# A change to a kernel

A Trainium2 kernel in raw Bass. Each change is traced through the code before it is run; then its result is given, and at the end why.

## The inputs

From the reference program:

~~~python
D_MODEL = 2048
BATCH = 1
SEQ = 512
DEPTH = 1
GRID_W = 64
CTX_LEN = 256
D_MIX = D_MODEL
D_FOURIER = D_MIX // 2
N_FOURIER_GROUPS = 4
FOURIER_GROUP = D_FOURIER // N_FOURIER_GROUPS
D_LRU = D_MIX - D_FOURIER
N_LRU_HEADS = 8
LRU_HEAD = D_LRU // N_LRU_HEADS
LRU_CONV = 4
LRU_C = 8.0
D_FF = 5632
FFN_CONV = 3
N_MOD = 6
EPS = 1e-6
POS_BASE = 10000.0
kernel_name = "hybrid_fourier_rglru_dit_block"
_drawn_inputs = setup_inputs
def setup_inputs(seed: int = 0) -> dict:
    key = jax.random.key(seed)
    ks = jax.random.split(key, 32)
    f32 = jnp.float32
    nrm = lambda k, shape, s: jax.random.normal(k, shape, f32) * s
    u = jax.random.uniform(ks[16], (DEPTH, 2, D_LRU), f32, 0.9, 0.999)
    a_base = u ** (1.0 / LRU_C)
    lam = jnp.log(a_base) - jnp.log1p(-a_base)
    return {
        "x": nrm(ks[0], (BATCH, SEQ, D_MODEL), 1.0),
        "c": nrm(ks[1], (BATCH, D_MODEL), 1.0),
        "ctx": nrm(ks[2], (BATCH, CTX_LEN, D_MODEL), 1.0),
        "c_ctx": nrm(ks[3], (D_MODEL,), 1.0),
        "w_ada": nrm(ks[4], (DEPTH, D_MODEL, N_MOD * D_MODEL), 0.5 * D_MODEL ** -0.5),
        "b_ada": nrm(ks[5], (DEPTH, N_MOD * D_MODEL), 0.01),
        "g_mix_pre": 1.0 + nrm(ks[6], (DEPTH, D_MODEL), 0.02),
        "g_mix_post": 1.0 + nrm(ks[7], (DEPTH, D_MODEL), 0.02),
        "g_ffn_pre": 1.0 + nrm(ks[8], (DEPTH, D_MODEL), 0.02),
        "g_ffn_post": 1.0 + nrm(ks[9], (DEPTH, D_MODEL), 0.02),
        "w_in": nrm(ks[10], (DEPTH, D_MODEL, D_FOURIER + 2 * D_LRU), D_MODEL ** -0.5),
        "conv_lru_w": nrm(ks[11], (DEPTH, LRU_CONV, D_LRU), LRU_CONV ** -0.5),
        "conv_lru_b": nrm(ks[12], (DEPTH, D_LRU), 0.01),
        "w_rec_gate": nrm(ks[13], (DEPTH, 2, N_LRU_HEADS, LRU_HEAD, LRU_HEAD), LRU_HEAD ** -0.5),
        "b_rec_gate": nrm(ks[14], (DEPTH, 2, D_LRU), 0.01),
        "w_in_gate": nrm(ks[15], (DEPTH, 2, N_LRU_HEADS, LRU_HEAD, LRU_HEAD), LRU_HEAD ** -0.5),
        "b_in_gate": nrm(ks[17], (DEPTH, 2, D_LRU), 0.01),
        "lru_lambda": lam,
        "w_fourier": nrm(ks[18], (DEPTH, N_FOURIER_GROUPS, FOURIER_GROUP, FOURIER_GROUP), FOURIER_GROUP ** -0.5),
        "b_fourier": nrm(ks[19], (DEPTH, D_FOURIER), 0.01),
        "w_out": nrm(ks[20], (DEPTH, D_MIX, D_MODEL), D_MIX ** -0.5),
        "w_up": nrm(ks[21], (DEPTH, D_MODEL, 2 * D_FF), D_MODEL ** -0.5),
        "conv_ffn_w": nrm(ks[22], (DEPTH, FFN_CONV, 2 * D_FF), FFN_CONV ** -0.5),
        "conv_ffn_b": nrm(ks[23], (DEPTH, 2 * D_FF), 0.01),
        "w_down": nrm(ks[24], (DEPTH, D_FF, D_MODEL), D_FF ** -0.5),
    }
def setup_inputs(seed=0):
    import zlib
    import numpy as np
    out = dict(_drawn_inputs(seed))
    spreads = {}
    factors = {'ctx': 5.817,
     'b_ada': 4.136,
     'g_mix_pre': 7.998,
     'g_mix_post': 8.0,
     'g_ffn_pre': 24.392,
     'g_ffn_post': 31.977,
     'conv_lru_b': 8.0,
     'b_rec_gate': 64.0,
     'b_in_gate': 64.0,
     'b_fourier': 64.0,
     'conv_ffn_b': 49.079}
    for name, (base, spread) in spreads.items():
        noise = np.random.default_rng([zlib.crc32(name.encode()), seed]).standard_normal(out[name].shape)
        drawn = base * np.exp(spread * noise) if base else spread * noise
        out[name] = __import__('jax').numpy.asarray(drawn.astype(out[name].dtype))
    for name, factor in factors.items():
        out[name] = (out[name] * factor).astype(out[name].dtype)
    return out
~~~

## The kernel

This version passes the check below. Parts that the changes do not touch are left out, as marked.

~~~python
from contextlib import ExitStack
import numpy as np
import concourse.bass as bass
from concourse import mybir
F32 = mybir.dt.float32
F32R = mybir.dt.float32r
ALU = mybir.AluOpType
ACT = mybir.ActivationFunctionType
ds = bass.ds
P = 128
D = 2048
KT = D // P
# ... lines 13 to 18 left out
FT = 5632 // P
CH = 4
UNIT = 8 * P
# ... lines 22 to 26 left out
for _h in range(2, 8):
    _n = SLOT0 + 4 * (_h - 2)
    UX[_h], UG[_h] = ((_n, _n + 1), (_n + 2, _n + 3)) if _h > 2 else ((_n + 2, _n + 3), (_n, _n + 1))
UF = [SLOT0 + 4 * 6 + 2 * n for n in range(2 * GROUPS)]
OUT_H = {}
for _m in range(4):
    OUT_H[_m] = (UF[-1] + 2 + _m, UF[-1] + 6 + _m)
for _m in range(4, KT):
    OUT_H[_m] = (UF[-1] + 10 + 2 * (_m - 4), UF[-1] + 11 + 2 * (_m - 4))
FIRST = 3
FFN0 = OUT_H[KT - 1][1] + 1
# ... lines 38 to 67 stand in the diff
UNITS = LAST_DOWN + KT // 2
KEPT = 4
H = L // 2
# ... lines 71 to 73 left out
WSUM = {UP[_p] + _w: 4 * (_p - CH) + _w for _p in range(CH, FT) for _w in range(4)}
NSUM = 3 * 2 * P
ASIDE = 16
SLOT, BEFORE, TURN = [], [], []
for _n in range(UNITS):
    SLOT.append(_n % RING)
# ... lines 80 to 86 left out
for _n in range(UNITS):
    COUNT[_n] = _n + 1 - sum(_d <= _n for _d in DOWN_TILE)
AFTER_OUT = {0: (), 1: (), 2: (OUT_H[4][1],), 3: OUT_H[5]}
for _m in range(4, KT):
# ... lines 91 to 100 left out
EARLY = 8
STRIPS_AT = {OUT_H[4][1]: (0, 1)}
for _i in range(2, EARLY):
# ... lines 104 to 106 left out
for _q in range(len(COLS) * KT):
    _s = _q % ASLOTS if _q < FFN_ADA * KT else 0
    _before = [_j for _j in range(_q) if ADA_RING[_j][0] == _s]
    ADA_RING.append((_s, len(_before) + 1, _before[-1] if _before else -1))
AFTER_H2 = {1: (FFN0 + 3,), 3: (FFN0 + 4,), 5: (FFN0 + 5,), 7: (FFN0 + 6,), 8: (FFN0 + 7,), 11: (FFN0 + 8,), 12: (FFN0 + 9,), 14: (FFN0 + 10,),
            15: (FFN0 + 11,)}
CROSS_AT = ((), (), (), (), (0, 1), (2, 3), (4, 5), (6, 7), (8,), (9,), (10,), (11,), (12,), (13,), (14,), ())
ADA_SLOT = (4, 4, 4, 4, 0, 4, 4, 4)
ADA_FREE = (0, 1, 2, 0, 3, 5, 6)
SUM_AFTER = {7: 2, 11: 3}
# ... lines 117 to 124 stand in the diff
                  ("g_ffn_pre", KT), ("g_ffn_post", KT), ("lam", 2 * HEADS), ("b_fourier", 8), ("lru_conv_w", 4 * HEADS),
                  ("lru_conv_b", HEADS), ("gate_b", 4 * HEADS)):
    PAR[_name] = (NPAR, _n)
    NPAR += _n
LATE = {}
NCONV = NLATE = 0
for _name, _n in (("ffn_conv_w", 3 * 2 * FT), ("ffn_conv_b", 2 * FT), ("row_pos", 8 * (L // GRID)), ("col_pos", 8 * GRID)):
    LATE[_name] = (NLATE, _n)
    NLATE += _n
    if _name == "ffn_conv_b":
        NCONV = NLATE
# ... lines 136 to 144 left out
def build(nc, x1_d, acc_d, x_t, ctx_t, par_d, late_d, stream, ada0, adabg, gates_d, tabs_d, wf_d, out_t):
    ctx = ExitStack()
    with ctx:
# ... lines 148 to 151 left out
        def twice(stack, raw, name, shape):
            with ExitStack() as s:
                first = sbuf(s, raw, shape)
# ... lines 155 to 244 left out
        with ExitStack() as s:
# ... lines 246 to 253 left out
            act_hi = sbuf(s, "act_hi", [P, CH, L], F32R)
            act_lo = sbuf(s, "act_lo", [P, CH, L], F32R)
        ss2 = up_sum[:, 0:L]
# ... lines 257 to 263 stand in the diff
            i = n - UNITS + KEPT
            return x0[:, 2 * i:2 * i + 2, :].rearrange("p k l -> p (k l)")
        def hi_unit(n):
            if n < UNITS - KEPT:
                return w_hi[:, at_slot(n)]
            i = n - UNITS + KEPT
            return h_hi[:, 2 * i:2 * i + 2, :].rearrange("p k l -> p (k l)")
        def lo_unit(n):
            if n < UNITS - KEPT:
                return w_lo[:, at_slot(n)]
            i = n - UNITS + KEPT
# ... lines 275 to 278 left out
        quarters_of = acc[:, :].rearrange("p (q four l) -> p q four l", four=4, l=H)
        t_lo_of = t_lo[:, :].rearrange("p (q four l) -> p q four l", four=4, l=H)
        def t_of(q, i):
            if (q, i) == (KICK, 2):
# ... lines 283 to 289 stand in the diff
            return (late_raw if k < KT // 2 else x0)[:, KT // 2 + k % 8, :]
        def x1_two(k):
            at = KT // 2 + k % 8
            return (late_raw if k < KT // 2 else x0)[:, at:at + 2, H:L]
        def last_square_home(i):
# ... lines 295 to 297 left out
            return cg[:, (i - SPLIT) // 2 % 2, ds(i % 2 * H, H)]
# ... lines 299 to 309 left out
        def strip_raw(i):
            if i < EARLY:
                return acc[:, ds((12 + 2 * (i % 2)) * L, 2 * L)]
            first = KT // 2 + 2 * ((i - EARLY) % 4)
# ... lines 314 to 317 left out
        bank = [ctx.enter_context(nc.psum_tensor(f"bank{i}", [P, 512], F32)) for i in range(8)]
# ... lines 319 to 322 left out
        tile_moved = [sem(f"tile_moved{i}") for i in range(4)]
        x1_kept, x1_in_again = sem("x1_kept"), sem("x1_in_again")
        blocks_summed, t_made, t_rounded, t_ready = sem("blocks_summed"), sem("t_made"), sem("t_rounded"), sem("t_ready")
        first_copied, sum_g, sum_v = sem("first_copied"), sem("sum_g"), sem("sum_v")
# ... lines 327 to 330 left out
        hi_done, lo_done, unit_used, down_done = sem("hi_done"), sem("lo_done"), sem("unit_used"), sem("down_done")
# ... lines 332 to 364 left out
        seed_g, seed_v, conv_g, conv_v = sem("seed_g"), sem("seed_v"), sem("conv_g"), sem("conv_v")
        ffn_gelu, ffn_prod, ffn_round, ffn_split = (sem(n) for n in ("ffn_gelu", "ffn_prod", "ffn_round", "ffn_split"))
        tail_scaled, out_pool = sem("tail_scaled"), sem("out_pool")
        x1_summed, out_copied = sem("x1_summed"), sem("out_copied")
        down_added, out_ready, stored = sem("down_added"), sem("out_ready"), sem("stored")
        def raw_sem(n):
            return (raw_in[SLOT[n]], 16 * TURN[n]) if n < UNITS - KEPT else (kept_in[n - UNITS + KEPT], 16)
        def used(n):
            if n in DOWN_TILE:
                return down_done, DOWN_TILE[n]
            return unit_used, COUNT[n]
        def positions(x, tables, k, n):
            first = NCONV if tables is pos0 else 0
            piece = x[:, k:k + n, :].rearrange("p k (r c) -> p k r c", c=GRID)
            if k < KT // 2:
                rows = L // GRID
                pos = lcol(tables, "row_pos", rows * k, rows * n, first).rearrange("p (k r o) -> p k r o", k=n, o=1)
            else:
                pos = lcol(tables, "col_pos", GRID * (k - KT // 2), GRID * n, first).rearrange("p (k o c) -> p k o c", k=n, o=1)
# ... lines 384 to 388 left out
        UF_BANK = [0, 1, 3, 2, 4, 0, 1, 3]
        M_BANK, P_BANK, Y_BANK = (6, 7), (5, 2), ((5, 2), (6, 7))
        OUT_BANK = (0, 1, 3, 4)
# ... lines 392 to 397 stand in the diff
            def load_unit(n):
                if n >= UNITS - KEPT:
# ... lines 400 to 406 stand in the diff
                sp.dma_start(ada0_raw[:, u % A0SLOTS, :], ada0[u]).then_inc(a0_in[u % A0SLOTS], 16)
            sp.dma_start(x0[:, 0:4, :], x_t[:, 0:4, :]).then_inc(quarter_in[0], 16)
            sp.dma_start(pos0[:, :], late_d[:, NCONV:NLATE]).then_inc(pos_in, 16)
            sp.dma_start(par[:, :], par_d).then_inc(par_in, 16)
            for i in range(1, 4):
                sp.dma_start(x0[:, 4 * i:4 * i + 4, :], x_t[:, 4 * i:4 * i + 4, :]).then_inc(quarter_in[i], 16)
            for i in range(2):
                sp.dma_start(c0[:, 8 * i:8 * i + 8, :], ctx_t[:, 8 * i:8 * i + 8, :]).then_inc(c_in[i], 16)
# ... lines 415 to 420 left out
            for h in range(HEADS):
                if h > 0:
                    sp.wait_ge(gates_done, 2 * h)
                sp.dma_start(g_raw[:, :], gates_d[h]).then_inc(gate_in, 16)
                for n in range(SLOT0 + 4 * h + 4, SLOT0 + 4 * h + 8):
                    load_unit(n)
            def load_strip(i):
                if i > 1:
                    sp.wait_ge(strip_used, i - 1)
                sp.dma_start(strip_raw(i), adabg[STRIPS * KT + i]).then_inc(strip_in[i % 2], 16)
            def load_sums():
                sp.wait_ge(*used(LAST_DOWN - 1))
                for i in range(4):
                    sp.wait_ge(tile_moved[i], 16 + 16 * (TILES // 4))
                for i in range(4):
                    sp.dma_start(acc[:, ds(4 * i * L, 4 * L)].rearrange("p (k l) -> p k l", k=4), acc_d[:, 4 * i:4 * i + 4, :]).then_inc(quarter_in[i], 16)
            def load_late_strips():
                sp.wait_ge(*used(OUT_H[KT - 1][1]))
# ... lines 439 to 442 left out
            for n in range(SLOT0 + 4 * HEADS + 4, UNITS):
# ... lines 444 to 446 left out
                if n in STRIPS_AT:
                    if n == OUT_H[4][1]:
                        sp.wait_ge(yc_ready, KT)
# ... lines 450 to 453 left out
                if n - FFN0 in (6, 8, 9, 11):
                    i = (6, 8, 9, 11).index(n - FFN0)
                    sp.wait_ge(h2_pre, 4 * i + 4)
                    sp.dma_start(x1_d[:, 4 * i:4 * i + 4, :], x1[:, 4 * i:4 * i + 4, :]).then_inc(x1_kept, 16)
            sp.wait_ge(x1_kept, 16 * 4)
            for i, half_of in enumerate((late_raw, x0)):
                sp.dma_start(half_of[:, KT // 2:KT, :], x1_d[:, 8 * i:8 * i + 8, :]).then_inc(x1_in_again, 16)
            for k in range(KT):
                sp.wait_ge(out_pool, k + 1)
                sp.dma_start(out_t[:, k, 0:H], x1_back(k)[:, 0:H]).then_inc(stored, 16)
            def store_two(i):
                sp.wait_ge(out_copied, i + 1)
                sp.dma_start(out_t[:, 2 * i:2 * i + 2, H:L], x1_two(2 * i)).then_inc(stored, 16)
            def store_one(k):
                sp.wait_ge(out_ready, k - BY_PE + 1)
                sp.dma_start(out_t[:, k, H:L], x1_back(k)[:, H:L]).then_inc(stored, 16)
# ... lines 470 to 476 left out
            sp.wait_ge(stored, 16 * (KT + len(SUM_BANK) + KT - BY_PE))
        @block.gpsimd
        def _(pool):
# ... lines 480 to 493 left out
            pool.wait_ge(*used(UX[7][1]))
# ... lines 495 to 507 left out
            pool.wait_ge(yc_ready, KT)
            pool.dma_start(late_par[:, :], late_d).then_inc(late_in, 16)
# ... lines 510 to 527 stand in the diff
                    block += 1
            pool.wait_ge(x1_in_again, 32)
            for k in range(KT):
# ... lines 531 to 534 left out
        def _(act):
            chain = Chain(act, act_chain)
            a = nc.scalar
            def hi(*units):
                for n in units:
                    act.wait_ge(*raw_sem(n))
                    if n in WSUM:
                        act.wait_ge(blocks_summed, sum(u <= n for u in WSUM))
                        a.activation(hi_unit(n), raw_unit(n), ACT.Copy)
                        raw, high, _ = sums_of(n)
                        a.activation(high, raw, ACT.Copy).then_inc(hi_done, 1)
                    else:
                        a.activation(hi_unit(n), raw_unit(n), ACT.Copy).then_inc(hi_done, 1)
# ... lines 548 to 579 left out
            a.activation(sq0[:, 0, :], bank[0][:, :], ACT.Copy).then_inc(x_total, 1)
# ... lines 581 to 584 left out
            def copy_rows(c):
# ... lines 586 to 588 left out
                a.activation(ada_rows[:, :], rows_bank(c)[:, 0:2 * P], ACT.Copy).then_inc(rows_copied, 1)
# ... lines 590 to 600 left out
            def gelu(h):
                if h < 2:
                    act.wait_ge(first_ug, h + 1)
                else:
                    act.wait_ge(*used(UG[h][1]))
                a.activation(tile(y_lru, h), bank[UG_BANK[h]][:, :], ACT.Gelu_apprx_tanh).then_inc(gelu_done, 1)
            def seeds(h):
                taps, bias = pcol("lru_conv_w", h * 4 + 2, 1), pcol("lru_conv_b", h, 1)
                act.wait_ge(*used(UX[h][1]))
# ... lines 610 to 637 left out
            def copy_uf(n):
                act.wait_ge(*used(UF[n] + 1))
                a.activation(tile(y_four, n), bank[UF_BANK[n]][:, :], ACT.Copy).then_inc(uf_copied, 1)
            def round_wf(g):
# ... lines 642 to 644 left out
                a.activation(wf_hi[:, :, :], wf_raw[:, :, :], ACT.Copy).then_inc(wf_hi_done, 1)
# ... lines 646 to 650 left out
            for h in range(HEADS):
# ... lines 652 to 655 left out
                a.activation(xc_hi[:, :], xc[:, h % 2, :], ACT.Copy).then_inc(xc_round, 1)
# ... lines 657 to 660 left out
                a.activation(g_hi[:, :], g_raw[:, :], ACT.Copy).then_inc(gate_hi, 1)
# ... lines 662 to 671 left out
                if h == 7:
                    act.wait_ge(chan_in, 32)
                    a.activation(chan_hi[:, :, :], chan_raw[:, :, :], ACT.Copy).then_inc(chan_hi_done, 1)
# ... lines 675 to 681 left out
            def round_eo(n):
# ... lines 683 to 686 left out
                a.activation(eo_hi[:, n % 2, :, :], eo[:, :, :], ACT.Copy).then_inc(eo_rounded, 1)
            def round_m(g):
# ... lines 689 to 691 left out
                for t in range(2):
                    a.activation(m_hi[:, t, :], bank[M_BANK[t]][:, :], ACT.Copy).then_inc(m_rounded, 1)
            def round_p(g):
# ... lines 695 to 697 left out
                for t in range(2):
                    a.activation(p_hi[:, t, :], bank[P_BANK[t]][:, :], ACT.Copy).then_inc(p_rounded, 1)
            def round_yc(n):
# ... lines 701 to 703 left out
                a.activation(h_hi[:, n, :], src, ACT.Copy).then_inc(yc_rounded, 1)
# ... lines 705 to 718 left out
            a.activation(tok_hi[:, :, :], tok_raw[:, :, :], ACT.Copy).then_inc(tok_hi_done, 1)
# ... lines 720 to 728 left out
            act.wait_ge(*used(UF[7] + 1))
# ... lines 730 to 757 left out
            def out_tile(m):
                act.wait_ge(*used(OUT_H[m][1]))
                b = bank[OUT_BANK[m % 4]]
                if m == KT - 1:
                    a.activation(tile(acc, m), b[:, :], ACT.Copy).then_inc(y_copied, 1)
# ... lines 763 to 766 left out
                if m < KT - 1:
                    a.activation(tile(acc, m), b[:, :], ACT.Copy).then_inc(y_copied, 1)
# ... lines 769 to 778 left out
            for k in range(KT):
# ... lines 780 to 782 left out
                hi(*AFTER_H2.get(k, ()))
                if k == 3:
                    act.wait_ge(strip_used, KT)
                    a.activation(ada_acc1[:, 0:2 * P], bank[2][:, 0:2 * P], ACT.Copy).then_inc(strip_copied, 1)
            def seed(src, dst, at, done):
                a.activation(dst, src, ACT.Identity, bias=lcol(late_par, "ffn_conv_b", at, 1),
# ... lines 789 to 795 stand in the diff
                    act.wait_ge(x1_kept, 16 * 4)
                    a.activation(kick_hi[:, :], kick_raw[:, :], ACT.Copy)
                a.activation(t_hi[:, q0:q0 + 4, 0, :], quarters_of[:, q0:q0 + 4, 0, :], ACT.Copy)
                a.activation(t_hi[:, q0:q0 + 4, 1:3, :], quarters_of[:, q0:q0 + 4, 2:4, :], ACT.Copy).then_inc(t_rounded, 1)
# ... lines 800 to 806 stand in the diff
                    act.wait_ge(ffn_split, n - 1)
                if n < CH:
                    b = UP_BANK(n)
                    gate, value = bank[b[0]][:, :], bank[b[1]][:, :]
                    act.wait_ge(*used(FFN0 + 3 * FIRST + n if n < FIRST else UP[n] + 3))
                else:
                    gate, value = up_sum[:, 0:L], up_sum[:, L:2 * L]
                    act.wait_ge(sum_g, n - CH + 1)
                seed(gate, cg[:, n % 2, :], n, seed_g)
                if n >= CH:
                    act.wait_ge(sum_v, n - CH + 1)
                if n > 0:
                    act.wait_ge(ffn_prod, n)
                seed(value, cv[:, :], n + FT, seed_v)
            def gelu_of(n):
                act.wait_ge(conv_g, n + 1)
                a.activation(cg[:, n % 2, :], cg[:, n % 2, :], ACT.Gelu_apprx_tanh).then_inc(ffn_gelu, 1)
            def round_first(half):
# ... lines 825 to 856 stand in the diff
                hi(u + 4, u + 5)
# ... lines 858 to 870 stand in the diff
                a.activation(rms, b, ACT.Sqrt, bias=eps[:, :], scale=1.0 / D).then_inc(std_done, 1)
            hi(LAST_DOWN + 3)
            seeds_of(FT - 1)
            gelu_of(FT - 1)
            act.wait_ge(ffn_prod, FT)
            round_act(CH - 1)
            act.wait_ge(ffn_split, FT)
            hi(*range(LAST_DOWN + 4, UNITS))
            for i, (m, a0, a1) in enumerate(LAST):
                act.wait_ge(down_added, TILES + i + 1)
# ... lines 881 to 888 left out
            for i, b in enumerate(SUM_BANK):
                act.wait_ge(x1_summed, i + 1)
                a.activation(x1_two(2 * i), bank[b][:, :].rearrange("p (k l) -> p k l", k=2), ACT.Copy).then_inc(out_copied, 1)
# ... lines 892 to 895 left out
        def _(pe):
            t = nc.tensor
            def three(out, w, w_l, v, v_l, start, stop):
                t.matmul(out, w, v, start=start, stop=False)
                t.matmul(out, w, v_l, start=False, stop=False)
                return t.matmul(out, w_l, v, start=False, stop=stop)
            def block_of(n, j):
                return hi_unit(n)[:, P * j:P * j + P], lo_unit(n)[:, P * j:P * j + P]
# ... lines 904 to 961 left out
            for c in range(NADA):
# ... lines 963 to 974 left out
                pe.wait_ge(lo_done, c + 1)
# ... lines 976 to 985 left out
            def half(out, n, which):
                pe.wait_ge(lo_done, n + 1)
# ... lines 988 to 996 left out
            def project_x(h):
                bx, bc = ux_bank(h)
                pe.wait_ge(xc_done, h - 1)
                for which in range(2):
                    n = UX[h][which]
                    pe.wait_ge(lo_done, n + 1)
# ... lines 1003 to 1108 left out
            def out_half(m):
                n = OUT_H[m][0]
                pe.wait_ge(lo_done, n + 1)
# ... lines 1112 to 1116 left out
            def out_rest(*ks):
                for k in ks:
                    pe.wait_ge(yc_ready, k + 1)
                for m in range(4):
                    n = OUT_H[m][1]
                    pe.wait_ge(lo_done, n + 1)
# ... lines 1123 to 1203 left out
            def first_pairs(kg, pairs, which=range(4)):
                pe.wait_ge(lo_done, FFN0 + FIRST * kg + pairs[-1] + 1)
# ... lines 1206 to 1228 left out
            def four_tiles(n, kg, b, first, last):
                pe.wait_ge(lo_done, n + 1)
# ... lines 1231 to 1237 left out
            def seven_products(n, w, b, free):
                alone_g, alone_v, common, parts = (bank[i] for i in b)
                pe.wait_ge(lo_done, n + 1)
                _, high, low = sums_of(n)
                first, last = w == 0, w == 3
                def sum_block(i, ab):
                    at = 2 * P * i + P * ab
                    return high[:, at:at + P], low[:, at:at + P]
                def bank_free(i):
                    if first and free:
                        pe.wait_ge(down_added, free - i)
                for ab in range(2):
                    q = QUADS[w][ab]
                    b11, b21 = ((h_hi[:, i, 0:H], h_lo[:, i, 0:H]) for i in (2 * q, 2 * q + 1))
                    b22 = h_hi[:, 2 * q + 1, H:L], h_lo[:, 2 * q + 1, H:L]
                    if ab == 0:
                        bank_free(3)
                    product(alone_v[:, 0:H], block_of(n, 6 + ab), t_of(q, 2), first and ab == 0, last and ab == 1)
                    if ab == 0:
                        bank_free(2)
                    product(common[:, 0:H], block_of(n, ab), b11, first and ab == 0, False)
                    if ab == 0:
                        bank_free(1)
                    product(alone_g[:, 0:H], block_of(n, 2 + ab), b21, first and ab == 0, False)
                    product(alone_g[:, H:L], block_of(n, 4 + ab), b22, False, last and ab == 1)
                bank_free(0)
                for ab in range(2):
                    q = QUADS[w][ab]
                    t1 = h_hi[:, 2 * q, H:L], h_lo[:, 2 * q, H:L]
                    product(parts[:, 0:H], sum_block(0, ab), t1, first and ab == 0, False)
                    product(common[:, H:L], sum_block(1, ab), t_of(q, 0), False, last and ab == 1)
                    mm = product(parts[:, H:L], sum_block(2, ab), t_of(q, 1), False, last and ab == 1)
# ... lines 1270 to 1310 stand in the diff
                    mm = three(bank[m % 4][:, 0:a1 - a0], *block_of(LAST_DOWN + m // 2, CH * (m % 2) + k), act_hi[:, k, a0:a1],
                               act_lo[:, k, a0:a1], k == 0, k == CH - 1)
                if k == CH - 1:
                    mm.then_inc(down_done, 1)
            def tail_totals():
                pe.wait_ge(sq_added, 3 * KT - 2 + SPLIT)
                for j in range(2):
                    mm = t.matmul(bank[4][:, j:j + 1], ss2[:, ds(P * j, P)], ones[:, 0:1], start=True, stop=True)
# ... lines 1319 to 1331 left out
            def residual_first(i):
# ... lines 1333 to 1338 left out
                else:
                    pe.wait_ge(down_added, TILES + KT + 8 + b + 1)
# ... lines 1341 to 1348 left out
            pe.wait_ge(ffn_split, FT - 1)
            pe.wait_ge(sum_v, FT - 1 - CH)
            for i in range(4):
                pe.wait_ge(lo_done, LAST_DOWN + i // 2 + 1)
                last_down(i, range(CH - 1))
            pe.wait_ge(ffn_split, FT)
            for i in range(4):
                last_down(i, (CH - 1,))
            for i in range(4, len(LAST)):
                if i < KT:
                    pe.wait_ge(lo_done, LAST_DOWN + i // 2 + 1)
                pe.wait_ge(down_added, TILES + i - 3)
# ... lines 1361 to 1371 left out
        def _(dve):
            chain = Chain(dve, dve_chain)
            v = nc.vector
            def lo(*units):
                for n in units:
                    dve.wait_ge(hi_done, n + 1)
                    if n in WSUM:
                        v.tensor_tensor(lo_unit(n), raw_unit(n), hi_unit(n).bitcast(F32), ALU.subtract)
                        raw, high, low = sums_of(n)
                        v.tensor_tensor(low, raw, high.bitcast(F32), ALU.subtract).then_inc(lo_done, 1)
                    else:
                        v.tensor_tensor(lo_unit(n), raw_unit(n), hi_unit(n).bitcast(F32), ALU.subtract).then_inc(lo_done, 1)
# ... lines 1384 to 1483 left out
            def convolve(h):
                bx, bc = ux_bank(h)
                dve.wait_ge(xc_seed, 2 * h + 2)
                for tap, off in ((0, -2), (1, -1), (3, 1)):
                    w = pcol("lru_conv_w", h * 4 + tap, 1)
                    for b, at, n in ((bx, C, L), (bc, 0, C)):
                        first, last = max(0, -off), min(n, n - off)
# ... lines 1491 to 1687 left out
            def place(i):
                dve.wait_ge(tile_moved[i // 2], 16)
# ... lines 1690 to 1764 left out
            for k in range(KT):
# ... lines 1766 to 1776 left out
                lo(*AFTER_H2.get(k, ()))
# ... lines 1778 to 1783 left out
            def split_act(n, q):
                dve.wait_ge(ffn_round, n + 1)
                v.tensor_tensor(act_lo[:, q, :], cg[:, q % 2, :], act_hi[:, q, :].bitcast(F32), ALU.subtract).then_inc(ffn_split, 1)
            shifts = mod_x[:, 3 * KT:4 * KT]
            apart = small[:, 0:KT // 2]
# ... lines 1789 to 1795 stand in the diff
                    shift_a, shift_b = shifts[:, 2 * q:2 * q + 1], shifts[:, 2 * q + 1:2 * q + 2]
                    chain.step(v.scalar_tensor_tensor(b2, b2, apart[:, q:q + 1], a2, ALU.add, ALU.subtract))
                    chain.wait()
                    chain.step(v.tensor_tensor(a2, a2, a1, ALU.subtract))
                    chain.wait()
                    chain.step(v.scalar_tensor_tensor(a1, a1, shift_a, b2, ALU.add, ALU.add))
                    chain.wait()
                    ins = v.scalar_tensor_tensor(kick_raw[:, :] if q == KICK else b1, b1, shift_b, a1, ALU.add, ALU.subtract)
# ... lines 1804 to 1810 stand in the diff
                    v.tensor_tensor(kick_lo[:, :], kick_raw[:, :], kick_hi[:, :].bitcast(F32), ALU.subtract)
                for at, to in ((slice(0, 1), slice(0, 1)), (slice(2, 4), slice(1, 3))):
                    ins = v.tensor_tensor(t_lo_of[:, q0:q0 + 4, at, :], quarters_of[:, q0:q0 + 4, at, :],
                                          t_hi[:, q0:q0 + 4, to, :].bitcast(F32), ALU.subtract)
                ins.then_inc(t_ready, 1)
            def split_first(half):
                q0 = 4 - 4 * half
                dve.wait_ge(t_rounded, half + 3)
                v.tensor_tensor(first_of_two(h_lo[:, 2 * q0:2 * q0 + 8, :]), quarters_of[:, q0:q0 + 4, 1, :],
                                first_of_two(h_hi[:, 2 * q0:2 * q0 + 8, :]).bitcast(F32), ALU.subtract).then_inc(t_ready, 1)
            def convolve_gate(n):
                gate = bank[UP_BANK(n)[0]] if n < CH else up_sum[:, 0:L]
                dve.wait_ge(seed_g, n + 1)
                convolve_ffn(gate, cg[:, n % 2, :], n, conv_g)
            def convolve_value(n):
                value = bank[UP_BANK(n)[1]] if n < CH else up_sum[:, L:2 * L]
                dve.wait_ge(seed_v, n + 1)
                convolve_ffn(value, cv[:, :], n + FT, conv_v)
            def multiply(n):
                dve.wait_ge(conv_v, n + 1)
                dve.wait_ge(ffn_gelu, n + 1)
                v.tensor_tensor(cg[:, n % 2, :], cg[:, n % 2, :], cv[:, :], ALU.mult).then_inc(ffn_prod, 1)
            def sum_blocks(n):
                dve.wait_ge(*raw_sem(n))
                raw = raw_unit(n)
                r1, r2, r3, r4 = (raw[:, 2 * P * i:2 * P * i + 2 * P] for i in range(4))
                sums, _, _ = sums_of(n)
                s1, s2, s3 = (sums[:, 2 * P * i:2 * P * i + 2 * P] for i in range(3))
                if WSUM[n] >= SETS:
                    dve.wait_ge(*used(max(u for u in WSUM if WSUM[u] == WSUM[n] - SETS)))
                chain.step(v.tensor_tensor(s1, r3, r4, ALU.add))
                chain.step(v.tensor_tensor(s3, r1, r3, ALU.subtract))
                chain.wait()
                chain.step(v.tensor_tensor(s2, s1, r1, ALU.subtract))
                chain.wait()
                v.tensor_tensor(r3, r2, s2, ALU.subtract).then_inc(blocks_summed, 1)
# ... lines 1847 to 1857 left out
            def pair_sums(n):
                alone_g, alone_v = (bank[i] for i in UP_BANK(n)[:2])
                dve.wait_ge(*used(UP[n] + 3))
# ... lines 1861 to 1890 stand in the diff
                convolve_gate(n - 1)
                lo(u + 3)
                sums_if(u + 4)
                convolve_value(n - 1)
                lo(u + 4)
                sums_if(u + 5)
                multiply(n - 1)
                lo(u + 5)
                split_act(n - 1, (n - 1) % CH)
                sums_if(u + 6)
                for unit in d:
# ... lines 1902 to 1919 left out
            def add_last(i):
                m, a0, a1 = LAST[i]
                dve.wait_ge(down_done, TILES + i + 1)
                dve.wait_ge(quarter_in[m // 4], 32)
                v.tensor_tensor(tile(acc, m, a0, a1), tile(acc, m, a0, a1), bank[m % 4][:, 0:a1 - a0], ALU.add).then_inc(down_added, 1)
# ... lines 1925 to 1994 left out
def columns(a):
    a = a.reshape(-1, P, *a.shape[1:])
    return np.moveaxis(a, 1, 0).reshape(P, -1)
def kernel(**inputs):
    import concourse.bacc as bacc
    from concourse.bass_utils import run_bass_kernel_spmd
    a = {k: np.asarray(val) for k, val in inputs.items()}
    w = {k: a[k][0] for k in a if k not in ("x", "c", "ctx", "c_ctx")}
    def feature_tiles(x):
        return np.ascontiguousarray(x.T.reshape(KT, P, -1).transpose(1, 0, 2))
    def units16(m):
        return m.reshape(2, 8, P, -1, P).transpose(3, 0, 2, 1, 4).reshape(-1, 2, P, UNIT)
# ... lines 2007 to 2015 stand in the diff
        stream[UX[h][0]:UX[h][1] + 1], stream[UG[h][0]:UG[h][1] + 1] = w_in[8 + h], w_in[16 + h]
    for n in range(8):
# ... lines 2018 to 2026 stand in the diff
    for n in range(FIRST, FT):
        u = UP[n]
        gate, value = w_up[n], w_up[FT + n]
        if n < CH:
            fours = [np.concatenate([gate[kg // 2][:, 512 * (kg % 2):][:, :512], value[kg // 2][:, 512 * (kg % 2):][:, :512]], axis=1) for kg in range(4)]
            stream[u], stream[u + 1], stream[u + 2], stream[u + 3] = fours[2], fours[3], fours[0], fours[1]
        else:
            for i, half in enumerate((1, 0)):
                twos = np.stack([gate[half], value[half]]).reshape(2, P, 2, 2, 2, P)
                stream[u + 2 * i:u + 2 * i + 2] = twos.transpose(2, 1, 0, 4, 3, 5).reshape(2, P, UNIT)
    assert stream.shape == (UNITS, P, UNIT)
# ... lines 2038 to 2076 left out
~~~

## The check

Each version is built for the chip and then run in the instruction-level simulator with its race detector on. The run must end, and the outputs must be finite and agree with the reference within bounds. A version can fail by a data race, a semaphore race, a deadlock, NaN or inf, wrong values, a read of memory that it has not written, or a refusal by the build. The simulator fills memory that was never written with NaN and refuses most reads of bytes that still belong to an earlier tile.

## Change 1, to the kernel above

~~~diff
--- before.py
+++ after.py
@@ -38,30 +38,32 @@
 UP = {}
 UP[FIRST] = FFN0 + 4 * FIRST
 R0 = UP[FIRST] + 4
-TWO = 2
-CHUNKS = (FT - CH) // TWO
-TILES = CHUNKS * KT
-def down_after(n):
-    if n < CH or n >= FT - 2:
-        return []
-    if n < CH + 2:
-        return [(n - CH, m) for m in range(KT)]
-    return [((n - 2) // 2, KT // 2 * (n % 2) + i) for i in range(KT // 2)]
-DOWN, AFTER_UP, TILES_BY, DOWN_TILE = {}, {}, {}, {}
-_n, _t = R0, 0
-for _p in range(CH, FT):
+def groups_after(n):
+    return {FIRST: (1, 2, 3), FT - 3: (1, 3), FT - 1: ()}.get(n, (n % 4,))
+DOWN, DOWN_UNITS, DOWN_TILE, TILES_IN, TILES_BY, WIDTH = {}, {}, {}, {}, {}, {}
+_n, _t, _next = UP[FIRST], 0, [0] * 4
+for _p in range(FIRST, FT):
     UP[_p] = _n
     _n += 4
-    AFTER_UP[_p] = []
-    for _c, _m in down_after(_p):
-        _t += 1
-        DOWN[_c, _m] = _n
-        if _m % 4 == 3:
-            DOWN_TILE[_n] = _t
-            AFTER_UP[_p].append(_n)
-            _n += 1
+    DOWN[_p] = []
+    _blocks = [(_m, _k) for _g in groups_after(_p) for _m in range(4 * _g, 4 * _g + 4) for _k in range(_next[_g], min(_p, FT - CH))]
+    DOWN_UNITS[_p] = range(_n, _n + (len(_blocks) + 7) // 8)
+    for _u in DOWN_UNITS[_p]:
+        TILES_IN[_u], WIDTH[_u] = [], P * min(8, len(_blocks) - 8 * (_u - _n))
+    for _i, (_m, _k) in enumerate(_blocks):
+        _u = _n + _i // 8
+        if _i == 0 or _blocks[_i - 1][0] != _m:
+            DOWN[_p].append((_m, []))
+            _t += 1
+        DOWN[_p][-1][1].append((_k, _u, _i % 8))
+        DOWN_TILE[_u] = _t
+        if _i == len(_blocks) - 1 or _blocks[_i + 1][0] != _m:
+            TILES_IN[_u].append(_t - 1)
+    for _g in groups_after(_p):
+        _next[_g] = min(_p, FT - CH)
     TILES_BY[_p] = _t
-assert _t == TILES
+    _n += len(DOWN_UNITS[_p])
+TILES = _t
 LAST_DOWN = _n
 for _u in range(KT // 2):
     DOWN_TILE[LAST_DOWN + _u] = TILES + 2 * _u + 2
@@ -117,8 +119,8 @@
 TAKE_AT = {8: 2, 12: 3}
 ADA_OUT = (0, 0, 1, 2, 3, 3, 3, 4, 4, 4, 4, 3, 3, 3, 2, 0)
 ADA_LOAD = (44, 47, 54, 62, 70)
-ADA_PAIRS = range(CH, CH + 2 * KT)
-FFN_SUM = {CH + KT: 5, CH + 2 * KT: 6}
+ADA_PAIRS = range(CH + 2, CH + 2 + 2 * KT)
+FFN_SUM = {CH + 2 + KT: 5, CH + 2 + 2 * KT: 6}
 PAR = {}
 NPAR = 0
 for _name, _n in (("ones", P), ("ident", P), ("pick", 4), ("quarters", 4), ("cond", 2 * KT), ("b_ada", 6 * KT), ("g_mix_pre", KT), ("g_mix_post", KT),
@@ -257,7 +259,7 @@
         ss_last = up_sum[:, L:2 * L]
         fin.close()
         def at_slot(n):
-            return ds(SLOT[n] * UNIT + (ASIDE if n >= R0 else 0), UNIT)
+            return ds(SLOT[n] * UNIT + (ASIDE if n >= R0 else 0), WIDTH.get(n, UNIT))
         def raw_unit(n):
             if n < UNITS - KEPT:
                 return w_raw[:, at_slot(n)]
@@ -283,7 +285,8 @@
                 return kick_hi[:, :], kick_lo[:, :]
             return t_hi[:, q, (0, 2, 1)[i], :], t_lo_of[:, q, (0, 3, 2)[i], :]
         def stage(i):
-            return quarters_of[:, 2 * i:2 * i + 2, 1, :]
+            q = 2 * ((i + 2) % 4)
+            return quarters_of[:, q:q + 2, 1, :]
         def in_stage(tile):
             return tile.rearrange("p (two l) -> p two l", two=2)
         def x1_back(k):
@@ -392,6 +395,8 @@
         def UP_BANK(n):
             return ((0, 1), (3, 4), (2, 7), (5, 6))[n] if n < CH else [4 * (n % 2) + i for i in range(4)]
         def DOWN_BANK(n, t):
+            if n == FIRST:
+                return (0, 1, 2, 3, 4, 7)[t % 6]
             return 4 * ((n + 1) % 2) + (1, 2, 0, 3)[t % 4]
         @block.sync
         def _(sp):
@@ -400,7 +405,7 @@
                     sp.wait_ge(*used(LAST_DOWN - 1))
                 elif BEFORE[n] >= 0:
                     sp.wait_ge(*used(BEFORE[n]))
-                sp.dma_start(raw_unit(n), stream[n]).then_inc(raw_sem(n)[0], 16)
+                sp.dma_start(raw_unit(n), stream[n][:, 0:WIDTH.get(n, UNIT)]).then_inc(raw_sem(n)[0], 16)
             def load_a0(u):
                 if u >= A0SLOTS:
                     sp.wait_ge(a0_used, u - A0SLOTS + 1)
@@ -510,18 +515,18 @@
             for i in range(4):
                 pool.dma_start(x1[:, 4 * i:4 * i + 4, :], x_t[:, 4 * i:4 * i + 4, :]).then_inc(tile_moved[i], 16)
                 load_ada(ADA_LOAD[i], ADA_LOAD[i + 1])
-            def add_down(t, c, m):
+            def add_down(t, m, first):
                 pool.wait_ge(down_added, t + 1)
-                if c == 0:
+                if first:
                     pool.dma_start(in_stage(acc_d[:, m, :]), stage(t % 4)).then_inc(tile_moved[t % 4], 16)
                 else:
                     pool.wait_ge(tile_moved[t % 4], 16 + 16 * (t // 4))
                     pool.dma_start(in_stage(acc_d[:, m, :]), stage(t % 4), accum_op=ALU.add).then_inc(tile_moved[t % 4], 16)
             taken, block = 0, FFN_ADA * KT + 1
             load_ada(ADA_LOAD[4], block)
-            for n in range(CH, FT):
-                for c, m in down_after(n):
-                    add_down(taken, c, m)
+            for n in range(FIRST, FT):
+                for m, blocks in DOWN[n]:
+                    add_down(taken, m, blocks[0][0] == 0)
                     taken += 1
                 if n in ADA_PAIRS and block < len(COLS) * KT:
                     load_ada(block, block + 1)
@@ -789,7 +794,7 @@
                              scale=lcol(late_par, "ffn_conv_w", at * 3 + 1, 1)).then_inc(done, 1)
             def round_act(q):
                 a.activation(act_hi[:, q, :], cg[:, q % 2, :], ACT.Copy).then_inc(ffn_round, 1)
-            for half in range(2):
+            def round_t(half):
                 q0 = 4 - 4 * half
                 act.wait_ge(t_made, half + 1)
                 if half == 0:
@@ -800,7 +805,7 @@
             def round_of(n):
                 act.wait_ge(ffn_prod, n + 1)
                 if n >= CH:
-                    act.wait_ge(down_done, KT * ((n - CH) // TWO + 1))
+                    act.wait_ge(down_done, TILES_BY[n])
                 round_act(n % CH)
             def seeds_of(n):
                 if n > 1:
@@ -825,32 +830,51 @@
                 q0 = 4 - 4 * half
                 act.wait_ge(*used(UP[FIRST] + 1 + 2 * half))
                 a.activation(first_of_two(h_hi[:, 2 * q0:2 * q0 + 8, :]), quarters_of[:, q0:q0 + 4, 1, :], ACT.Copy).then_inc(t_rounded, 1)
-            for n in range(FIRST):
-                u = FFN0 + 3 * FIRST + n
-                act.wait_ge(*used(u))
-                hi(*range(u + 3, u + 4 + (n == FIRST - 1)))
-                if n > 0:
-                    round_of(n - 1)
-                seeds_of(n)
-                gelu_of(n)
-            round_of(FIRST - 1)
-            hi(R0)
-            round_first(0)
-            hi(R0 + 1)
-            round_first(1)
-            hi(R0 + 2)
             def copy_first(n):
                 act.wait_ge(*used(UP[n] + 3))
                 act.wait_ge(conv_v, n)
                 a.activation(up_sum[:, 0:H], bank[UP_BANK(n)[2]][:, 0:H], ACT.Copy).then_inc(first_copied, 1)
-            def take_down(n, t):
-                act.wait_ge(down_done, t + 1)
-                if t >= 4:
-                    act.wait_ge(tile_moved[t % 4], 16 + 16 * (t // 4))
-                a.activation(stage(t % 4), in_stage(bank[DOWN_BANK(n, t)][:, :]), ACT.Copy).then_inc(down_added, 1)
-            taken = 0
+            def take_down(n, *tiles):
+                for t in tiles:
+                    act.wait_ge(down_done, t + 1)
+                    if t >= 4:
+                        act.wait_ge(tile_moved[t % 4], 16 + 16 * (t // 4))
+                    else:
+                        act.wait_ge(t_ready, 2 if t < 2 else 4)
+                    a.activation(stage(t % 4), in_stage(bank[DOWN_BANK(n, t)][:, :]), ACT.Copy).then_inc(down_added, 1)
+            u, d = UP[FIRST], DOWN_UNITS[FIRST][0]
+            hi(u)
+            round_t(0)
+            hi(u + 1)
+            seeds_of(0)
+            gelu_of(0)
+            round_t(1)
+            hi(u + 2)
+            round_of(0)
+            seeds_of(1)
+            gelu_of(1)
+            hi(u + 3)
+            round_of(1)
+            seeds_of(2)
+            gelu_of(2)
+            hi(d)
+            round_of(2)
+            hi(d + 1)
+            round_first(0)
+            hi(d + 2)
+            round_first(1)
+            hi(d + 3)
+            take_down(FIRST, 0)
+            hi(d + 4)
+            take_down(FIRST, 1, 2)
+            hi(UP[CH])
+            take_down(FIRST, 3, 4, 5)
+            hi(UP[CH] + 1)
+            take_down(FIRST, 6, 7, 8)
+            hi(UP[CH] + 2)
+            take_down(FIRST, 9, 10, 11)
             for n in range(CH, FT):
-                u, d = UP[n], AFTER_UP[n]
+                u = UP[n]
                 seeds_of(n - 1)
                 hi(u + 3)
                 gelu_of(n - 1)
@@ -858,13 +882,11 @@
                 round_of(n - 1)
                 hi(u + 6)
                 copy_first(n)
-                for unit in d:
-                    for t in range(taken, taken + 2):
-                        take_down(n, t)
+                for unit in DOWN_UNITS[n]:
+                    tiles = TILES_IN[unit]
+                    take_down(n, *tiles[:len(tiles) // 2])
                     hi(unit + 3)
-                    for t in range(taken + 2, taken + 4):
-                        take_down(n, t)
-                    taken += 4
+                    take_down(n, *tiles[len(tiles) // 2:])
             def tail_root(half):
                 act.wait_ge(totals, half + 1)
                 rms, b = (cv[:, H:L], bank[5][:, 0:H]) if half else (tot[:, 0:2], bank[4][:, 0:2])
@@ -1270,41 +1292,39 @@
                 mm.then_inc(unit_used, 1)
             def up_pair(n):
                 if n == CH:
-                    pe.wait_ge(conv_v, CH - 1)
-                    pe.wait_ge(t_ready, 3)
-                elif not AFTER_UP[n - 1]:
-                    pe.wait_ge(sum_v, n - 1 - CH)
+                    pe.wait_ge(t_ready, 2)
                 for w in range(4):
                     if n == CH and w == 2:
                         pe.wait_ge(t_ready, 4)
-                    seven_products(UP[n] + w, w, UP_BANK(n), TILES_BY[n - 1] if n > CH and AFTER_UP[n - 1] else 0)
-            def down(n, taken):
-                if n == CH:
-                    pe.wait_ge(conv_v, CH)
-                else:
-                    pe.wait_ge(sum_v, n - CH)
+                    seven_products(UP[n] + w, w, UP_BANK(n), TILES_BY[n - 1] - (2 if n == CH else 0))
+            def down(n, taken, banks):
                 if n in FFN_SUM:
                     sum_ada(FFN_SUM[n], bank[7])
-                for i, (c, m) in enumerate(down_after(n)):
-                    t, u = taken + i, DOWN[c, m]
-                    pe.wait_ge(ffn_split, TWO * c + TWO)
-                    if m % 4 == 0:
-                        pe.wait_ge(lo_done, u + 1)
-                    if i >= 4:
-                        pe.wait_ge(down_added, t - 3)
+                for i, (m, blocks) in enumerate(DOWN[n]):
+                    t = taken + i
+                    if i >= banks:
+                        pe.wait_ge(down_added, t - banks + 1)
                     if i == 3 and n in FFN_SUM:
                         pe.wait_ge(ada_read, FFN_SUM[n] + 1)
-                    for k in range(TWO):
-                        q = (TWO * c + k) % CH
-                        mm = three(bank[DOWN_BANK(n, t)][:, :], *block_of(u, TWO * (m % 4) + k), act_hi[:, q, :], act_lo[:, q, :],
-                                   k == 0, k == TWO - 1)
+                    for k, unit, j in blocks:
+                        if j == 0:
+                            pe.wait_ge(lo_done, unit + 1)
+                        pe.wait_ge(ffn_split, k + 1)
+                        mm = three(bank[DOWN_BANK(n, t)][:, :], *block_of(unit, j), act_hi[:, k % CH, :], act_lo[:, k % CH, :],
+                                   k == blocks[0][0], k == blocks[-1][0])
                     mm.then_inc(down_done, 1)
             for i, kg in enumerate((2, 3, 0, 1)):
                 four_tiles(UP[FIRST] + i, kg, UP_BANK(3), KT // 2, KT // 2 - 1)
+            pe.wait_ge(conv_v, FIRST)
+            down(FIRST, 0, 6)
             for n in range(CH, FT):
                 up_pair(n)
-                if AFTER_UP[n]:
-                    down(n, TILES_BY[n - 1] if n > CH else 0)
+                if n == CH:
+                    pe.wait_ge(conv_v, CH)
+                    pe.wait_ge(down_added, TILES_BY[FIRST])
+                else:
+                    pe.wait_ge(sum_v, n - CH)
+                down(n, TILES_BY[n - 1], 4)
             def last_down(i, ks):
                 m, a0, a1 = LAST[i]
                 for k in ks:
@@ -1789,7 +1809,7 @@
             by_two = shifts.rearrange("p (q two) -> p q two", two=2)
             chain.step(v.tensor_tensor(apart, by_two[:, :, 1], by_two[:, :, 0], ALU.subtract))
             chain.wait()
-            for half in range(2):
+            def make_t(half):
                 q0 = 4 - 4 * half
                 for q in range(q0, q0 + 4):
                     a1, a2, b1, b2 = (quarters_of[:, q, i, :] for i in range(4))
@@ -1804,7 +1824,7 @@
                     if q < q0 + 3:
                         chain.step(ins)
                 ins.then_inc(t_made, 1)
-            for half in range(2):
+            def split_t(half):
                 q0 = 4 - 4 * half
                 dve.wait_ge(t_rounded, half + 1)
                 if half == 0:
@@ -1861,30 +1881,47 @@
                 chain.wait()
                 v.tensor_tensor(up_sum[:, 0:L], up_sum[:, 0:L], alone_g[:, :], ALU.add).then_inc(sum_g, 1)
                 v.tensor_tensor(up_sum[:, L:L + H], up_sum[:, L:L + H], alone_v[:, 0:H], ALU.add).then_inc(sum_v, 1)
-            for n in range(FIRST):
-                u = FFN0 + 3 * FIRST + n
-                lo(*range(u + 3, u + 4 + (n == FIRST - 1)))
-                if n > 0:
-                    split_act(n - 1, n - 1)
-                convolve_gate(n)
-                convolve_value(n)
-                multiply(n)
-            split_act(FIRST - 1, FIRST - 1)
-            sum_blocks(R0)
-            split_first(0)
-            sum_blocks(R0 + 1)
-            lo(R0)
-            split_first(1)
-            sum_blocks(R0 + 2)
-            lo(R0 + 1)
             def sums_if(n):
                 if n in WSUM:
                     sum_blocks(n)
+            u, d = UP[FIRST], DOWN_UNITS[FIRST][0]
+            make_t(0)
+            lo(u)
+            make_t(1)
+            lo(u + 1)
+            convolve_gate(0)
+            convolve_value(0)
+            multiply(0)
+            lo(u + 2)
+            split_act(0, 0)
+            convolve_gate(1)
+            convolve_value(1)
+            multiply(1)
+            lo(u + 3)
+            split_act(1, 1)
+            convolve_gate(2)
+            convolve_value(2)
+            multiply(2)
+            lo(d)
+            split_t(0)
+            split_act(2, 2)
+            lo(d + 1)
+            split_first(0)
+            split_t(1)
+            lo(d + 2)
+            split_first(1)
+            lo(d + 3)
+            sum_blocks(UP[CH])
+            lo(d + 4)
+            sum_blocks(UP[CH] + 1)
+            lo(UP[CH])
+            sum_blocks(UP[CH] + 2)
+            lo(UP[CH] + 1)
             for n in range(CH, FT):
-                u, d = UP[n], AFTER_UP[n]
+                u, d = UP[n], DOWN_UNITS[n]
                 lo(u + 2)
                 if n > CH:
-                    if not AFTER_UP[n - 1]:
+                    if not DOWN_UNITS[n - 1]:
                         common_sums(n - 1)
                     pair_sums(n - 1)
                 sum_blocks(u + 3)
@@ -2007,9 +2044,8 @@
     w_in = units16(w["w_in"])
     w_out = units16(np.concatenate([w["w_out"][D // 2:], w["w_out"][:D // 2]]))
     w_up = units16(w["w_up"])
-    by_two = w["w_down"][:CHUNKS * TWO * P].reshape(CHUNKS, TWO, P, 4, 4, P).transpose(0, 3, 2, 4, 1, 5).reshape(CHUNKS, 4, P, UNIT)
-    by_four = w["w_down"][CHUNKS * TWO * P:].reshape(CH, P, 8, 2, P).transpose(2, 1, 3, 0, 4).reshape(8, P, UNIT)
-    stream = np.empty((UNITS, P, UNIT), np.float32)
+    by_four = w["w_down"][(FT - CH) * P:].reshape(CH, P, 8, 2, P).transpose(2, 1, 3, 0, 4).reshape(8, P, UNIT)
+    stream = np.zeros((UNITS, P, UNIT), np.float32)
     firsts = w_in[[16, 17, 8, 9]].reshape(4, 2, P, 4, 2, P)
     stream[0:8] = firsts.transpose(1, 3, 2, 0, 4, 5).reshape(8, P, UNIT)
     for h in range(2, HEADS):
@@ -2018,9 +2054,10 @@
         stream[UF[n]:UF[n] + 2] = w_in[n]
     for m in range(KT):
         stream[OUT_H[m][0]], stream[OUT_H[m][1]] = w_out[m]
-    for c in range(CHUNKS):
-        for m in range(0, KT, 4):
-            stream[DOWN[c, m]] = by_two[c, m // 4]
+    for n in DOWN:
+        for m, blocks in DOWN[n]:
+            for k, unit, j in blocks:
+                stream[unit, :, P * j:P * j + P] = w["w_down"][P * k:P * k + P, P * m:P * m + P]
     stream[LAST_DOWN:] = by_four
     both = np.stack([w_up[:FIRST], w_up[FT:FT + FIRST]]).reshape(2, FIRST, 2, P, 2, 4 * P)
     stream[FFN0:FFN0 + 4 * FIRST] = both.transpose(2, 4, 1, 3, 0, 5).reshape(4 * FIRST, P, UNIT)
~~~

### Trace

1. The hunks in order.
- Stream layout: `groups_after`, `DOWN`, `DOWN_UNITS`, `TILES_IN`, `WIDTH`, `DOWN_TILE`, `TILES_BY` replace the two-wide chunks; `LAST_DOWN` moves.
- `ADA_PAIRS` and `FFN_SUM` shift by 2.
- `at_slot` and the unit DMA take a width; `stage(i)` picks other quarters of `acc`.
- `DOWN_BANK` gains a six-bank case for `n == FIRST`.
- Pool's `add_down` takes `first`; its loop starts at FIRST.
- ACT: `round_t` becomes a function, `round_of` waits `TILES_BY[n]`, `take_down` waits `t_ready`, and the prelude is new.
- PE: `up_pair` waits and its `free` value, `down` with `banks`, and a new `down(FIRST, 0, 6)`.
- DVE: `make_t`, `split_t` and a new prelude.
- Host: `stream` is filled from `DOWN`; `np.zeros`.

2. Layout, run by hand. `_p = 3`: groups 1, 2, 3 with k 0..2 give 12 tiles of 3 blocks, 36 blocks, 5 units, the last of width 512. `TILES_BY[3] = 12`. `_p = 4`: group 0, k 0..3, 16 blocks, 2 units. `_p = 5`: group 1, k 3..4, 8 blocks, 1 unit. `_p = 6`: group 2, k 3..5, 12 blocks, 2 units. `_p = 40`: group 0, k 36..39. `_p = 41`: group 1 with k 37..39 and group 3 with k 39. `_p = 42`: group 2, k 38..39. `_p = 43`: none. Every (m, k) with k < 40 appears once, so coverage closes. Each visit adds a multiple of 4 tiles, so t % 4 equals m % 4.

3. Does a rounded activation get overwritten before use? `round_of(n)` writes slot n % 4, which held k = n-4, after `act.wait_ge(down_done, TILES_BY[n])`. k = n-4 is taken by groups visited at pairs n-3..n, all four residues. For n = 4, groups 1..3 took k = 0 at pair 3 and group 0 at pair 4. For n = 42, k = 38 went at 40, 41 (k 37..39), 39 for group 3 (k up to 38) and 42. Closed.

4. Units that end inside a tile. At `_p = 3`, unit 0 holds tiles 0 and 1 and two blocks of tile 2; `DOWN_TILE` of unit 0 becomes 3, so its reuse waits for the whole tile. `if j == 0: pe.wait_ge(lo_done, unit + 1)` catches each new unit on its first block. A width of 512 covers blocks 0..3 of the last unit, the only ones used. Closed.

5. Prefetch order of `hi` and `lo`. The prelude reaches `hi(UP[CH] + 2)`; the loop starts at `hi(u + 3)`. For n = 5 (one unit), `hi(u+3..u+6)` then `hi(u+7)`, which is UP[6]+2. For n = 43, the last is u+6 = LAST_DOWN+2, followed by `hi(LAST_DOWN + 3)`. No unit is skipped or repeated. `RING` and `SETS` are left out, so their margin is not computed.

6. `t` semaphores. ACT increments `t_rounded` in the order round_t(0), round_t(1), round_first(0), round_first(1). `split_t` waits half+1 and `split_first` waits half+3, which match. DVE's `t_ready` order is split_t(0), split_first(0), split_t(1), split_first(1): values 1..4. The stream puts half 1 first for a pair, so w 0 and 1 use q 4..7, covered by `t_ready` 2; w = 2 waits 4. Closed.

7. Does `stage` overwrite quarters still being read? `stage(0)` is q 4, 5 and `stage(1)` q 6, 7; `stage(2)` and `stage(3)` are q 0..3, all at index 1. `split_first(0)` reads index 1 of q 4..7 and ends at `t_ready` 2; `split_first(1)` ends at 4. `act.wait_ge(t_ready, 2 if t < 2 else 4)` fits exactly. Closed.

8. DRAM accumulation. Tile t of the same m always uses `tile_moved[t % 4]`, and the wait `16 + 16 * (t // 4)` counts every earlier move on it, the x1 load's 16 included. The first move of m has k = 0, for m 0..3 at pair 4. Closed.

9. Entry to `down(FIRST)`. Its banks are 0, 1, 2, 3, 4, 7. Pairs 0..2 use (0,1), (3,4), (2,7). `pe.wait_ge(conv_v, FIRST)` means all three are convolved. Pair 3 stays in 5, 6. For i >= 6, `pe.wait_ge(down_added, t - 5)` frees tile t-6, the same bank. Closed.

10. Exit from `down(FIRST)` into `up_pair(4)`. Which tiles remain in banks 0..3? By `(0, 1, 2, 3, 4, 7)[t % 6]`: tile 6 in bank 0, 7 in bank 1, 8 in bank 2, 9 in bank 3, 10 in bank 4, 11 in bank 7. `take_down` increments `down_added` once per tile in order, so bank 1 is copied out only at `down_added` 8, bank 2 at 9, bank 0 at 7, bank 3 at 10.

11. What does PE wait for? `UP_BANK(4)` is [0, 1, 2, 3], so alone_g is bank 0, alone_v bank 1, common bank 2, parts bank 3. `free` is 12 - 2 = 10 and `bank_free(i)` waits `free - i`.
- `bank_free(3)` waits 7, then `product(alone_v[:, 0:H], ...)` writes bank 1; 8 is needed.
- `bank_free(2)` waits 8, then common writes bank 2; 9 is needed.
- `bank_free(1)` waits 9 for bank 0; 7 is needed.
- `bank_free(0)` waits 10 for bank 3; 10 is needed.

The offsets suit the steady order `(1, 2, 0, 3)[t % 4]`: last tiles T-4..T-1 land in banks 1, 2, 0, 3 and need T-3, T-2, T-1, T. The first-group order is 0, 1, 2, 3, so banks 1 and 2 are each released one tile early.

12. Does another wait cover the gap? Before this write PE has `t_ready` 2 and `lo_done` for UP[4]. ACT issues `hi(UP[CH])` before `take_down(FIRST, 3, 4, 5)`, so neither implies tile 7. The last wait in `down(FIRST)` is `down_added` 6, for tile 11. `down_added >= TILES_BY[FIRST]` stands after `up_pair(4)`. Nothing orders ACT's read of tile 7 before PE's write to bank 1.

13. The overlap is also likely in time: ACT runs `take_down(FIRST, 6, 7, 8)` back to back, so after tile 6 raises the count to 7, PE may start on bank 1 while ACT reads tile 7. Both touch all 128 partitions of columns 0..255. The Trainium skill's PSUM page says a TensorE write and a ScalarE read on one bank and quadrant at once is a collision with wrong data.

14. Remaining places. `down(4)` uses banks 5, 6, 4, 7 after `conv_v` 4 and `down_added` 12, so pair 3 and tiles 10, 11 are out. Later pairs use the steady order, whose offsets match. `FFN_SUM` at 22 and 38 uses bank 7, and i == 3 is the bank-7 tile for even n, guarded by `ada_read`. No deadlock cycle appears in the printed lines.

15. Ranking. The fault is the missing order between ACT's copy of tile 7 (bank 1), likewise tile 8 (bank 2), and the start of pair 4. It is unordered on every schedule, and a race detector would report it before any final value is compared; overwritten tiles would be a consequence. The forecast is a data race in PSUM.

Verdict before the run: it fails with a data race (chance of passing: 4 in 100).

### Result

The version failed with a data race.

~~~text
PsumBankConflict: PSUM bank conflict (core 0): PE WRITE(bank1) and the earlier Activation READ(bank1) both use PSUM bank 1, partitions 0-31, and nothing orders them: the earlier instruction is Activation instruction #492 and engine PE is only synchronized with Activation instructions through #491.
Prior Instruction I-2702 : ACT Activation wait:S[tile_moved3]>=32 out=[dt.float32@acc_set+2304:[[8192, 128], [1024, 2], [1, 256]]] in=[dt.float32@bank1_set:[[512, 128], [1, 512]], 0, 1, 0] func=ActivationFunctionType.Copy  update:S[down_added]++1
Current Instruction I-8922 :  PE Matmult wait:S[down_added]>=7 out=[dt.float32@bank1_set:[[512, 128], [1, 256]]] in=[dt.float32r@kick_hi_set:[[256, 128], [1, 256]], dt.float32r@w_hi_set+1808:[[5184, 128], [1, 128]]] start_tensor_calc=True stop_tensor_calc=False tile_size=(128, 128) tile_position=(0, 0) 
~~~

## Trying a fix

Steps 10 and 11 found it: the `tile_moved3>=32` copy, #492, is tile 7 leaving bank 1, while PE's `down_added>=7` covers only tile 6, #491. Reordering `DOWN_BANK` makes releases follow `bank_free`, for bank 2 as well; longer waits would disturb the steady pairs.

~~~diff
--- before.py
+++ after.py
@@ -397,5 +397,5 @@
         def DOWN_BANK(n, t):
             if n == FIRST:
-                return (0, 1, 2, 3, 4, 7)[t % 6]
+                return (1, 2, 0, 3, 4, 7)[t % 6]
             return 4 * ((n + 1) % 2) + (1, 2, 0, 3)[t % 4]
         @block.sync
~~~

Tiles 6, 7, 8 and 9 now leave banks 1, 2, 0 and 3 at counts 7, 8, 9 and 10, exactly what pair 4 waits for. Entry is unaffected, because `conv_v` 3 frees all six banks, and each bank still returns after six tiles. PE and ACT share the same function. The remaining risk is a second fault in the new prelude or in ring margins that are not printed, hidden until now by the early stop. Chance of passing: 77 in 100.

The patched version passed the check.

The run confirms the new bank order in the simulator; the patched version was not run on a chip. The patch cures the fault: the existing waits release the right banks, no wait is added, and no part of the change is given up. "longer waits would disturb the steady pairs" is false: a wait under `if n == CH` touches pair 4 alone. Bank 2's gap, mended by the same line, was never reported separately.

## Why change 1 failed

The deciding rule, that a PE write and an ACT read of one bank and quadrant must be ordered, comes from the message and the Trainium skill's PSUM page. Before the change no down tile preceded pair 4, which waited for `conv_v` at `CH - 1` and passed `free` as 0. By that page an overlap on a chip raises `PSUM_COLLISION` and mostly gives the reader wrong data. No chip run is shown.

The trace in hindsight. Steps 10 and 11 decided it and hold: the bank order and the `free - i` arithmetic.

Step 13 is false in "back to back": each of those three copies first waits on `tile_moved[t % 4]`, at 32 for tiles 6 and 7 and at 48 for tile 8, so a DMA completion can stand between them. The missing order is unaffected. Step 12's "last wait" holds only for `down_added`: the `ffn_split` waits of tile 11, up to 3, follow it, and they do not imply tile 7's copy either.

Step 5 left the `RING` and `SETS` margins open, and step 6's claim that w 0 and 1 use q 4..7 rests on `QUADS`, which is left out. Step 9, and the try's sentence that `conv_v` 3 frees all six banks, rest on `convolve_ffn`, whose body is left out. For the simulator, the patched version's pass shows no fault from any of these, and no deadlock.

To carry over. When one group of tiles gets its own PSUM bank order, recompute for the next writer which tile last sits in each bank and the count that releases it; staggered waits built for another order can release a bank too early.
